# Weight preparation with three staging tiles and a DRAM copy reused by the second half, mixer output spilled to DRAM, and background work re-paced per phase

A Trainium2 kernel in Tile, reviewed for correctness before it was run.

## The reference

~~~python
import math
import jax
import jax.numpy as jnp
from jax import lax
import numpy as np
D_MODEL = 1024
BATCH = 1
SEQ = 2048
DEPTH = 1
GRID_W = 64
CTX_LEN = 256
N_MIXERS = 4
D_FF = 4 * D_MODEL
N_MOD = 6
EPS = 1e-6
CONV_W = 3
HG_HEAD_DIM = 128
HG_HEADS = D_MODEL // HG_HEAD_DIM
HG_CHUNK = 32
S5_GROUP = 16
S5_GROUPS = D_MODEL // S5_GROUP
S5_STATE = 64
S5_DT_MIN = 1e-3
S5_DT_MAX = 1e-1
NA_HEADS = 16
NA_HEAD_DIM = D_MODEL // NA_HEADS
NA_ROWS = 8
NA_COLS = 16
NA_STRIP = 2 * NA_COLS
kernel_name = 'hybrid_interleaved_dit_block'
def _layers_of(mixer):
    return len(range(mixer, DEPTH, N_MIXERS))
def rmsnorm(x, g):
    xf = x.astype(jnp.float32)
    y = xf * lax.rsqrt(jnp.mean(xf * xf, axis=-1, keepdims=True) + EPS)
    return (y * g.astype(jnp.float32)).astype(x.dtype)
def modulate(h, shift, scale):
    return h * (1 + scale) + shift
def squared_relu_mlp(h, w_in, w_out):
    return jnp.square(jax.nn.relu(h @ w_in)) @ w_out
def depthwise_conv3(u, w):
    return lax.conv_general_dilated(u, w.astype(u.dtype)[:, None, :], window_strides=(1,),
                                    padding=((1, 1),), dimension_numbers=('NWC', 'WIO', 'NWC'),
                                    feature_group_count=u.shape[-1])
def short_gated_conv(h, w_in, conv_w, w_out):
    b_gate, c_gate, v = jnp.split(h @ w_in, 3, axis=-1)
    return (b_gate * depthwise_conv3(c_gate * v, conv_w)) @ w_out
def gla_chunked(q, k, v, log_f, s0):
    bsz, seq, nh, dk = q.shape
    dv = v.shape[-1]
    nc = seq // HG_CHUNK
    def chunks(t):
        return t.reshape(bsz, nc, HG_CHUNK, nh, t.shape[-1]).transpose(1, 0, 3, 2, 4)
    qc, kc, vc = chunks(q.astype(jnp.float32)), chunks(k.astype(jnp.float32)), chunks(v)
    b = jnp.cumsum(chunks(log_f.astype(jnp.float32)), axis=3)
    b_mid = b[:, :, :, HG_CHUNK // 2 - 1:HG_CHUNK // 2]
    b_last = b[:, :, :, -1:]
    scores = jnp.einsum('nbhtk,nbhsk->nbhts', qc * jnp.exp(b - b_mid), kc * jnp.exp(b_mid - b))
    prefix = jnp.tril(jnp.ones((HG_CHUNK, HG_CHUNK), dtype=bool))
    o_intra = jnp.einsum('nbhts,nbhsv->nbhtv', jnp.where(prefix, scores, 0.0), vc)
    q_out = qc * jnp.exp(b)
    k_state = kc * jnp.exp(b_last - b)
    decay_chunk = jnp.exp(b_last[:, :, :, 0, :])
    def step(s, xs):
        q_o, k_s, v_s, a = xs
        o = jnp.einsum('bhtk,bhkv->bhtv', q_o, s)
        s = a[..., None] * s + jnp.einsum('bhtk,bhtv->bhkv', k_s, v_s)
        return s, o
    s_fin, o_inter = lax.scan(step, s0, (q_out, k_state, vc, decay_chunk))
    o = (o_intra + o_inter).transpose(1, 0, 3, 2, 4).reshape(bsz, seq, nh, dv)
    return o, s_fin
def hgrn2_mixer(h_ctx, h_lat, w_in, lower_bound, g_norm, w_out, ctx_out):
    bsz = h_lat.shape[0]
    s0 = jnp.zeros((bsz, HG_HEADS, HG_HEAD_DIM, HG_HEAD_DIM), jnp.float32)
    def heads(t):
        return t.reshape(*t.shape[:2], HG_HEADS, HG_HEAD_DIM)
    def forget(t):
        f = lower_bound + (1 - lower_bound) * jax.nn.sigmoid(t.astype(jnp.float32))
        return heads(1 - f), heads(jnp.log(f))
    def project(h):
        q, inp, gate, f_fwd, f_bwd = jnp.split(h @ w_in, 5, axis=-1)
        return heads(q), heads(inp), gate, forget(f_fwd), forget(f_bwd)
    def flip(t):
        return t[:, ::-1]
    qc, vc, gc, (kcf, lcf), (kcb, lcb) = project(h_ctx)
    ql, vl, gl, (klf, llf), (klb, llb) = project(h_lat)
    oc_f, st_f = gla_chunked(qc, kcf, vc, lcf, s0)
    ol_f, _ = gla_chunked(ql, klf, vl, llf, st_f)
    oc_b, st_b = gla_chunked(flip(qc), flip(kcb), flip(vc), flip(lcb), s0)
    ol_b, _ = gla_chunked(flip(ql), flip(klb), flip(vl), flip(llb), st_b)
    def readout(o, gate):
        o = rmsnorm(o, g_norm.reshape(HG_HEADS, HG_HEAD_DIM))
        o = o.reshape(*o.shape[:2], D_MODEL).astype(gate.dtype)
        return (o * jax.nn.silu(gate)) @ w_out
    y_lat = readout(ol_f + flip(ol_b), gl)
    y_ctx = readout(oc_f + flip(oc_b), gc) if ctx_out else None
    return y_ctx, y_lat
def s5_discretise(lam_re, lam_im, log_dt, b_re, b_im):
    lam_re = jnp.minimum(lam_re.astype(jnp.float32), -1e-4)
    lam_im = lam_im.astype(jnp.float32)
    dt = jnp.exp(log_dt.astype(jnp.float32))[:, None]
    mag = jnp.exp(lam_re * dt)
    a_re, a_im = mag * jnp.cos(lam_im * dt), mag * jnp.sin(lam_im * dt)
    den = lam_re * lam_re + lam_im * lam_im
    f_re = ((a_re - 1) * lam_re + a_im * lam_im) / den
    f_im = (a_im * lam_re - (a_re - 1) * lam_im) / den
    b_re, b_im = b_re.astype(jnp.float32), b_im.astype(jnp.float32)
    bb_re = f_re[..., None] * b_re - f_im[..., None] * b_im
    bb_im = f_re[..., None] * b_im + f_im[..., None] * b_re
    return a_re, a_im, bb_re, bb_im
def s5_scan(bu_re, bu_im, a_re, a_im, init, reverse):
    if init is not None:
        i_re, i_im = init
        first = -1 if reverse else 0
        bu_re = bu_re.at[:, first].add(a_re * i_re - a_im * i_im)
        bu_im = bu_im.at[:, first].add(a_re * i_im + a_im * i_re)
    seq = bu_re.shape[1]
    a_seq_re = jnp.broadcast_to(a_re, (1, seq) + a_re.shape)
    a_seq_im = jnp.broadcast_to(a_im, (1, seq) + a_im.shape)
    def combine(e1, e2):
        a1r, a1i, b1r, b1i = e1
        a2r, a2i, b2r, b2i = e2
        return (a2r * a1r - a2i * a1i, a2r * a1i + a2i * a1r,
                a2r * b1r - a2i * b1i + b2r, a2r * b1i + a2i * b1r + b2i)
    _, _, x_re, x_im = lax.associative_scan(combine, (a_seq_re, a_seq_im, bu_re, bu_im),
                                            axis=1, reverse=reverse)
    return x_re, x_im
def s5_mixer(h_ctx, h_lat, lam_re, lam_im, log_dt, b_re, b_im, c_re, c_im, d_skip, w_glu, ctx_out):
    def grouped(h):
        return h.reshape(*h.shape[:2], S5_GROUPS, S5_GROUP).astype(jnp.float32)
    u_c, u_l = grouped(h_ctx), grouped(h_lat)
    d = d_skip.reshape(S5_GROUPS, S5_GROUP).astype(jnp.float32)
    y_c, y_l = d * u_c, d * u_l
    for direction in range(2):
        reverse = direction == 1
        a_re, a_im, bb_re, bb_im = s5_discretise(lam_re[direction], lam_im[direction],
                                                 log_dt[direction], b_re, b_im)
        cr, ci = c_re[direction].astype(jnp.float32), c_im[direction].astype(jnp.float32)
        def drive(u):
            return (jnp.einsum('bsgc,gnc->bsgn', u, bb_re), jnp.einsum('bsgc,gnc->bsgn', u, bb_im))
        def readout(xr, xi):
            return jnp.einsum('bsgn,gcn->bsgc', xr, cr) - jnp.einsum('bsgn,gcn->bsgc', xi, ci)
        xc_re, xc_im = s5_scan(*drive(u_c), a_re, a_im, None, reverse)
        end = 0 if reverse else -1
        xl_re, xl_im = s5_scan(*drive(u_l), a_re, a_im, (xc_re[:, end], xc_im[:, end]), reverse)
        y_l = y_l + readout(xl_re, xl_im)
        if ctx_out:
            y_c = y_c + readout(xc_re, xc_im)
    def glu(y):
        z = jax.nn.gelu(y.reshape(*y.shape[:2], D_MODEL)).astype(w_glu.dtype)
        val, gate = jnp.split(z @ w_glu, 2, axis=-1)
        return val * jax.nn.sigmoid(gate)
    return (glu(y_c) if ctx_out else None), glu(y_l)
def neighbourhood_attention(h_ctx, h_lat, w_qkv, rpb, w_out, ctx_out):
    bsz, seq, _ = h_lat.shape
    rows = seq // GRID_W
    kr = min(NA_ROWS, rows)
    n_cb = GRID_W // NA_COLS
    n_loc = kr * NA_STRIP
    scale = NA_HEAD_DIM ** -0.5
    def heads(t):
        return t.reshape(*t.shape[:2], NA_HEADS, NA_HEAD_DIM)
    q_l, k_l, v_l = (heads(t) for t in jnp.split(h_lat @ w_qkv, 3, axis=-1))
    k_c, v_c = (heads(t) for t in jnp.split(h_ctx @ w_qkv[:, D_MODEL:], 2, axis=-1))
    r = jnp.arange(rows)
    key_rows = jnp.clip(r - kr // 2, 0, rows - kr)[:, None] + jnp.arange(kr)
    qcol = (jnp.arange(n_cb) * NA_COLS)[:, None] + jnp.arange(NA_COLS)
    key_cols = (jnp.clip(jnp.arange(n_cb) * NA_COLS - NA_COLS // 2, 0, GRID_W - NA_STRIP)[:, None]
                + jnp.arange(NA_STRIP))
    q_start = jnp.clip(qcol - NA_COLS // 2, 0, GRID_W - NA_COLS)[..., None]
    kcol = key_cols[:, None, :]
    in_win = jnp.tile((kcol >= q_start) & (kcol < q_start + NA_COLS), (1, 1, kr))
    dr = key_rows - r[:, None] + (NA_ROWS - 1)
    dc = jnp.clip(kcol - qcol[..., None], 1 - NA_COLS, NA_COLS - 1) + (NA_COLS - 1)
    bias = rpb[:, dr[:, None, None, :, None], dc[None, :, :, None, :]]
    bias = bias.reshape(NA_HEADS, rows, n_cb, NA_COLS, n_loc).astype(jnp.float32)
    def gather(t):
        g = t.reshape(bsz, rows, GRID_W, NA_HEADS, NA_HEAD_DIM)
        g = g[:, key_rows[:, None, :, None], key_cols[None, :, None, :]]
        return g.reshape(bsz, rows, n_cb, n_loc, NA_HEADS, NA_HEAD_DIM)
    q_b = q_l.reshape(bsz, rows, n_cb, NA_COLS, NA_HEADS, NA_HEAD_DIM)
    k_win, v_win = gather(k_l), gather(v_l)
    s_loc = jnp.einsum('brjqhd,brjkhd->bhrjqk', q_b, k_win).astype(jnp.float32) * scale + bias
    s_loc = jnp.where(in_win, s_loc, -jnp.inf)
    s_ctx = jnp.einsum('brjqhd,bkhd->bhrjqk', q_b, k_c).astype(jnp.float32) * scale
    p = jax.nn.softmax(jnp.concatenate([s_loc, s_ctx], axis=-1), axis=-1).astype(v_l.dtype)
    o = (jnp.einsum('bhrjqk,brjkhd->brjqhd', p[..., :n_loc], v_win)
         + jnp.einsum('bhrjqk,bkhd->brjqhd', p[..., n_loc:], v_c))
    y_lat = o.reshape(bsz, seq, D_MODEL) @ w_out
    y_ctx = None
    if ctx_out:
        q_c = heads(h_ctx @ w_qkv[:, :D_MODEL])
        s_cc = jnp.einsum('bqhd,bkhd->bhqk', q_c, k_c).astype(jnp.float32) * scale
        p_cc = jax.nn.softmax(s_cc, axis=-1).astype(v_c.dtype)
        o_c = jnp.einsum('bhqk,bkhd->bqhd', p_cc, v_c)
        y_ctx = o_c.reshape(bsz, h_ctx.shape[1], D_MODEL) @ w_out
    return y_ctx, y_lat
def setup_inputs(seed: int = 0) -> dict:
    key = jax.random.key(seed)
    keys = iter(jax.random.split(key, 32))
    f32 = jnp.float32
    def normal(shape, std):
        return jax.random.normal(next(keys), shape, f32) * std
    n_a, n_b, n_c, n_d = (_layers_of(m) for m in range(N_MIXERS))
    d = D_MODEL
    lam_shape = (n_c, 2, S5_GROUPS, S5_STATE)
    return {
        'x': normal((BATCH, SEQ, d), 1.0),
        'c': normal((BATCH, d), 1.0),
        'ctx': normal((BATCH, CTX_LEN, d), 1.0),
        'c_ctx': normal((d,), 1.0),
        'ada_w': normal((DEPTH, d, N_MOD * d), 0.5 * d ** -0.5),
        'ada_b': normal((DEPTH, N_MOD * d), 0.02),
        'norm_gains': 1.0 + normal((DEPTH, 4, d), 0.02),
        'mlp_w_in': normal((DEPTH, d, D_FF), d ** -0.5),
        'mlp_w_out': normal((DEPTH, D_FF, d), D_FF ** -0.5),
        'sc_w_in': normal((n_a, d, 3 * d), d ** -0.5),
        'sc_conv': normal((n_a, CONV_W, d), CONV_W ** -0.5),
        'sc_w_out': normal((n_a, d, d), d ** -0.5),
        'hg_w_in': normal((n_b, d, 5 * d), d ** -0.5),
        'hg_lower_bound': normal((DEPTH, d), 0.1),
        'hg_norm': 1.0 + normal((n_b, d), 0.02),
        'hg_w_out': normal((n_b, d, d), d ** -0.5),
        's5_lam_re': -0.5 + normal(lam_shape, 0.01),
        's5_lam_im': math.pi * jnp.arange(S5_STATE, dtype=f32) + normal(lam_shape, 0.01),
        's5_log_dt': jax.random.uniform(next(keys), (n_c, 2, S5_GROUPS), f32,
                                        math.log(S5_DT_MIN), math.log(S5_DT_MAX)),
        's5_b_re': normal((n_c, S5_GROUPS, S5_STATE, S5_GROUP), (2 * S5_GROUP) ** -0.5),
        's5_b_im': normal((n_c, S5_GROUPS, S5_STATE, S5_GROUP), (2 * S5_GROUP) ** -0.5),
        's5_c_re': normal((n_c, 2, S5_GROUPS, S5_GROUP, S5_STATE), (2 * S5_STATE) ** -0.5),
        's5_c_im': normal((n_c, 2, S5_GROUPS, S5_GROUP, S5_STATE), (2 * S5_STATE) ** -0.5),
        's5_d': normal((n_c, d), 1.0),
        's5_w_glu': normal((n_c, d, 2 * d), d ** -0.5),
        'na_w_qkv': normal((n_d, d, 3 * d), d ** -0.5),
        'na_rpb': normal((n_d, NA_HEADS, 2 * NA_ROWS - 1, 2 * NA_COLS - 1), 0.1),
        'na_w_out': normal((n_d, d, d), d ** -0.5),
    }
def reference(x, c, ctx, c_ctx, ada_w, ada_b, norm_gains, mlp_w_in, mlp_w_out,
              sc_w_in, sc_conv, sc_w_out, hg_w_in, hg_lower_bound, hg_norm, hg_w_out,
              s5_lam_re, s5_lam_im, s5_log_dt, s5_b_re, s5_b_im, s5_c_re, s5_c_im, s5_d, s5_w_glu,
              na_w_qkv, na_rpb, na_w_out):
    lb_all = jnp.cumsum(jax.nn.softmax(hg_lower_bound.astype(jnp.float32), axis=0), axis=0)
    lb_all = lb_all - lb_all[0]
    h_lat, h_ctx = x, ctx
    for i in range(DEPTH):
        kind, j = i % N_MIXERS, i // N_MIXERS
        ctx_out = i < DEPTH - 1
        mod_lat = [m[:, None, :] for m in jnp.split(jax.nn.silu(c) @ ada_w[i] + ada_b[i], N_MOD, axis=-1)]
        mod_ctx = jnp.split(jax.nn.silu(c_ctx) @ ada_w[i] + ada_b[i], N_MOD, axis=-1)
        g_pre, g_post, g_pre_ff, g_post_ff = norm_gains[i]
        a_lat = modulate(rmsnorm(h_lat, g_pre), mod_lat[0], mod_lat[1])
        a_ctx = modulate(rmsnorm(h_ctx, g_pre), mod_ctx[0], mod_ctx[1]) if (ctx_out or kind != 0) else None
        if kind == 0:
            y_lat = short_gated_conv(a_lat, sc_w_in[j], sc_conv[j], sc_w_out[j])
            y_ctx = short_gated_conv(a_ctx, sc_w_in[j], sc_conv[j], sc_w_out[j]) if ctx_out else None
        elif kind == 1:
            y_ctx, y_lat = hgrn2_mixer(a_ctx, a_lat, hg_w_in[j], lb_all[i], hg_norm[j], hg_w_out[j], ctx_out)
        elif kind == 2:
            y_ctx, y_lat = s5_mixer(a_ctx, a_lat, s5_lam_re[j], s5_lam_im[j], s5_log_dt[j], s5_b_re[j],
                                    s5_b_im[j], s5_c_re[j], s5_c_im[j], s5_d[j], s5_w_glu[j], ctx_out)
        else:
            y_ctx, y_lat = neighbourhood_attention(a_ctx, a_lat, na_w_qkv[j], na_rpb[j], na_w_out[j], ctx_out)
        h_lat = h_lat + mod_lat[2] * rmsnorm(y_lat.astype(h_lat.dtype), g_post)
        if ctx_out:
            h_ctx = h_ctx + mod_ctx[2] * rmsnorm(y_ctx.astype(h_ctx.dtype), g_post)
        f_lat = squared_relu_mlp(modulate(rmsnorm(h_lat, g_pre_ff), mod_lat[3], mod_lat[4]), mlp_w_in[i], mlp_w_out[i])
        h_lat = h_lat + mod_lat[5] * rmsnorm(f_lat.astype(h_lat.dtype), g_post_ff)
        if ctx_out:
            f_ctx = squared_relu_mlp(modulate(rmsnorm(h_ctx, g_pre_ff), mod_ctx[3], mod_ctx[4]), mlp_w_in[i], mlp_w_out[i])
            h_ctx = h_ctx + mod_ctx[5] * rmsnorm(f_ctx.astype(h_ctx.dtype), g_post_ff)
    return h_lat
_drawn_inputs = setup_inputs
def setup_inputs(seed=0):
    import zlib
    import numpy as np
    out = dict(_drawn_inputs(seed))
    spreads = {}
    factors = {'norm_gains': 3.828}
    for name, (base, spread) in spreads.items():
        noise = np.random.default_rng([zlib.crc32(name.encode()), seed]).standard_normal(out[name].shape)
        drawn = base * np.exp(spread * noise) if base else spread * noise
        out[name] = jnp.asarray(drawn.astype(out[name].dtype))
    for name, factor in factors.items():
        out[name] = (out[name] * factor).astype(out[name].dtype)
    return out
~~~

## The kernel before

This version passed the check below.

~~~python
from contextlib import ExitStack
import numpy as _np
import concourse.bass as bass
import concourse.tile as tile
from concourse import mybir
from concourse._compat import with_exitstack
F32 = mybir.dt.float32
F32R = mybir.dt.float32r
AF = mybir.ActivationFunctionType
ALU = mybir.AluOpType
P = 128
D = 1024
SEQ = 2048
DFF = 4096
KT = D // P
KP = KT // 2
TB = 512
NS = SEQ // (2 * TB)
NCH = DFF // D
EPS = 1e-6
PRODUCTS = (("a", "11", "11"), ("b", "S1", "T1"), ("a", "S2", "T2"), ("c", "12", "21"), ("a", "S3", "T3"),
            ("b", "S4", "22"), ("a", "22", "T4"))
TARGETS = ((0, 0, True), (1, 1, True), (0, 1, True), (0, 0, False), (1, 1, False), (0, 1, False), (1, 0, True))
@with_exitstack
def conv_block_kernel(ctx: ExitStack, tc: tile.TileContext, xt, c, cols, ada, w_sci, w_sco, w_in, w_out, out):
    nc = tc.nc
    const = ctx.enter_context(tc.tile_pool(name="const", bufs=1))
    work = ctx.enter_context(tc.tile_pool(name="work", bufs=2))
    psum = ctx.enter_context(tc.tile_pool(name="psum", bufs=1, space=bass.MemoryType.PSUM))
    dram = ctx.enter_context(tc.tile_pool(name="dram", bufs=1, space=bass.MemoryType.DRAM))
    bufs = {"ts": 38, "wf": 4, "wr": 8, "st": 4}
    def pair(name, tag="ts", dtype=F32):
        return work.tile([P, 2, TB], dtype, tag=tag, bufs=bufs[tag], name=name)
    def dram_pair(name):
        return dram.tile([P, 2, TB], F32, name=name)
    def load(src, name, tag="ts"):
        t = pair(name, tag)
        nc.sync.dma_start(t, src)
        return t
    c_sb = pair("c_sb", "st").rearrange("p s n -> p (s n)")
    nc.sync.dma_start(c_sb, bass.AP(tensor=c.tensor, offset=c.offset, ap=[[0, P], [1, D]]))
    cols_sb = const.tile([P, 13, KT], F32, name="cols_sb")
    nc.sync.dma_start(cols_sb, cols)
    gain_sb, adab_sb, convw_sb = cols_sb[:, 0:4], cols_sb[:, 4:10], cols_sb[:, 10:13]
    onesf = const.tile([P, P], F32, name="onesf")
    nc.vector.memset(onesf, 1.0)
    ones = const.tile([P, P], F32R, name="ones")
    nc.vector.tensor_copy(ones, onesf)
    silu = const.tile([P, D], F32, name="silu")
    nc.scalar.activation(silu, c_sb, AF.Sigmoid)
    nc.vector.tensor_mul(silu, silu, c_sb)
    warm = const.tile([P, 1], F32, name="warm")
    nc.scalar.activation(warm, silu[:, 0:1], AF.Abs_reciprocal_sqrt)
    sb1 = const.tile([P, 2, KT], F32, name="sb1")
    nc.vector.tensor_scalar(sb1, adab_sb[:, 1:5:3, :], 1.0, None, op0=ALU.add)
    mods = const.tile([P, 6, KT], F32, name="mods")
    sh1, sc1, G2, sh2, sc2, G5 = (mods[:, m] for m in range(6))
    edge = const.tile([P, 3, KT], F32, name="edge")
    def split(hi, lo, src):
        nc.scalar.copy(hi, src)
        nc.vector.tensor_sub(lo, src, hi.bitcast(F32))
    def halves(src, name, tag):
        hi, lo = pair(f"{name}_hi", tag, F32R), pair(f"{name}_lo", tag, F32R)
        split(hi, lo, src)
        return hi, lo
    def lone(src, name, tag):
        t = pair(name, tag, F32R)
        split(t[:, 0], t[:, 1], src)
        return t
    def one(res, name, t):
        res[name] = t[:, 0], t[:, 1]
    def two(res, names, tiles):
        for i, n in enumerate(names):
            res[n] = tuple(t[:, i] for t in tiles)
    def weights(src, name, res):
        x0, x2, x3 = (pair(f"{name}_x{i}", "wf") for i in (0, 2, 3))
        nc.sync.dma_start(x0, src[:, 0:2])
        nc.sync.dma_start(x3[:, 1], src[:, 3])
        nc.sync.dma_start(x2[:, 0], src[:, 2])
        yield
        x1 = pair(f"{name}_x1", "wf")
        nc.vector.tensor_add(x1[:, 0], x0[:, 1], x3[:, 1])
        nc.vector.tensor_sub(x1[:, 1], x1[:, 0], x0[:, 0])
        one(res, "11", lone(x0[:, 0], f"{name}_11", "wr"))
        two(res, ("S1", "S2"), halves(x1, f"{name}_s12", "wr"))
        yield
        nc.vector.tensor_sub(x2[:, 1], x0[:, 0], x0[:, 1])
        nc.vector.tensor_sub(x3[:, 0], x2[:, 0], x1[:, 1])
        yield
        two(res, ("12", "S3"), halves(x2, f"{name}_12", "wr"))
        yield
        two(res, ("S4", "22"), halves(x3, f"{name}_22", "wr"))
        yield
    def feature_tiles(name):
        return [pair(f"{name}_y{i}") for i in (0, 2, 3)]
    def load_source(y, src0, src1):
        nc.sync.dma_start(y[0], src0)
        nc.sync.dma_start(y[1][:, 0], src1[:, 0])
        nc.sync.dma_start(y[2][:, 0], src1[:, 1])
    def features(y, name, to=None):
        steps = features_steps(y, name, to)
        while True:
            try:
                next(steps)
            except StopIteration as end:
                return end.value
    def features_steps(y, name, to=None):
        y0, y2, y3 = y
        y1 = pair(f"{name}_y1")
        nc.vector.tensor_sub(y1[:, 0], y0[:, 1], y0[:, 0])
        nc.vector.tensor_sub(y2[:, 1], y3[:, 0], y0[:, 1])
        nc.vector.tensor_sub(y1[:, 1], y3[:, 0], y1[:, 0])
        nc.vector.tensor_sub(y3[:, 1], y2[:, 0], y1[:, 1])
        tiles = [lone(y0[:, 0], f"{name}_11", "ts")]
        if to:
            store_part(to, tiles, 0)
        for i, x in enumerate((y1, y2, y3)):
            yield
            tiles += halves(x, f"{name}_{i}", "ts")
            if to:
                store_part(to, tiles, 2 * i + 1)
                store_part(to, tiles, 2 * i + 2)
        return None if to else of_tiles(tiles)
    def store_part(to, tiles, i):
        nc.sync.dma_start(to[i], tiles[i].bitcast(F32))
    def of_tiles(tiles):
        res = {}
        one(res, "11", tiles[0])
        for i, names in enumerate((("T1", "T2"), ("21", "T3"), ("22", "T4"))):
            two(res, names, tiles[1 + 2 * i:3 + 2 * i])
        return res
    def feature_store(name):
        return [[dram_pair(f"{name}_{kp}_{i}") for i in range(7)] for kp in range(KP)]
    def load_features(store, name):
        tiles = [[None] * 7 for _ in range(KP)]
        for group in ((0,), (1, 2), (3, 4), (5, 6)):
            for kp in range(KP):
                for i in group:
                    t = tiles[kp][i] = pair(f"{name}{kp}_{i}", "ts", F32R)
                    nc.gpsimd.dma_start(t, store[kp][i].bitcast(F32R))
        return [of_tiles(x) for x in tiles]
    def product(a, b, e, name, add, between):
        banks = {}
        for m, ((bank, an, bn), (i, j, first)) in enumerate(zip(PRODUCTS, TARGETS)):
            new = bank not in banks
            if new:
                banks[bank] = psum.tile([P, TB], F32, tag="acc", bufs=6, name=f"{name}_{bank}")
            ps = banks[bank]
            for kp in range(KP):
                cs = slice(kp * P, (kp + 1) * P)
                (lh, ll), (rh, rl) = a[an], b[kp][bn]
                for n, (l, r) in enumerate(((lh, rh), (lh, rl), (ll, rh))):
                    nc.tensor.matmul(ps, l[:, cs], r, start=new and kp == 0 and n == 0,
                                     stop=kp == KP - 1 and n == 2, skip_group_check=True)
            dst = e[1 + j][:, 0] if i and len(e) == 3 else e[i][:, j]
            with tc.high_priority():
                if first and not add:
                    nc.scalar.copy(dst, ps)
                else:
                    nc.vector.tensor_add(dst, ps, dst)
            between(m)
    class RootMean:
        def __init__(self, name):
            self.name, self.acc, self.eps = name, None, EPS * D / P
        def add(self, *src):
            sq = pair(f"{self.name}_sq", "st")
            for i, x in enumerate(src):
                nc.scalar.activation(sq[:, i] if len(src) == 2 else sq, x, AF.Square)
            if self.acc is None:
                self.acc = sq
            elif self.eps:
                nc.vector.scalar_tensor_tensor(self.acc, sq, self.eps, self.acc, op0=ALU.add, op1=ALU.add)
                self.eps = 0
            else:
                nc.vector.tensor_add(self.acc, self.acc, sq)
        def rows(self):
            hi, lo = halves(self.acc, self.name, "st")
            ps = psum.tile([P, 2, TB], F32, tag="tp", bufs=1, name=f"{self.name}_ps")
            for i in range(2):
                nc.tensor.matmul(ps[:, i], ones, hi[:, i], start=True, stop=False)
                nc.tensor.matmul(ps[:, i], ones, lo[:, i], start=False, stop=True)
            r, v = pair(f"{self.name}_r", "st"), pair(f"{self.name}_v", "st")
            nc.scalar.activation(r, ps, AF.Abs_reciprocal_sqrt, scale=1.0 / D)
            nc.vector.scalar_tensor_tensor(v, ps, -0.5 / D, r, op0=ALU.mult, op1=ALU.mult)
            nc.vector.tensor_mul(v, v, r)
            nc.vector.scalar_tensor_tensor(r, v, 1.5, r, op0=ALU.add, op1=ALU.mult)
            return r
    def modulate(y, k, r, sc, sh):
        for t, rr, j in ((y[0], r, k), (y[1][:, 0], r[:, 0], k + KP), (y[2][:, 0], r[:, 1], k + KP)):
            nc.vector.scalar_tensor_tensor(t, t, sc[:, j:j + 1], rr, op0=ALU.mult, op1=ALU.mult)
            nc.scalar.activation(t, t, AF.Identity, bias=sh[:, j:j + 1])
    def mod_sum(m, j):
        t = pair(f"ada{m}_{j}", "st").rearrange("p s n -> p (s n)")
        nc.sync.dma_start(t, ada[m, j])
        nc.vector.scalar_tensor_tensor(t, t, 1.0, silu, op0=ALU.mult, op1=ALU.mult, accum_out=mods[:, m, j:j + 1])
    def mod_first(j):
        for m in range(2):
            mod_sum(m, j)
        s = slice(j, j + 1)
        nc.vector.tensor_add(sh1[:, s], sh1[:, s], adab_sb[:, 0, s])
        nc.vector.scalar_tensor_tensor(sc1[:, s], sc1[:, s], sb1[:, 0, s], gain_sb[:, 0, s], op0=ALU.add, op1=ALU.mult)
    def mod_rest():
        for m in (2, 4, 3, 5):
            for j in range(KT):
                mod_sum(m, j)
                yield
            d = mods[:, m]
            if m == 3:
                nc.vector.tensor_add(d, d, adab_sb[:, 3])
            elif m == 4:
                nc.vector.tensor_add(d, d, sb1[:, 1])
                nc.vector.tensor_mul(d, d, gain_sb[:, 2])
            else:
                nc.vector.tensor_add(d, d, adab_sb[:, m])
                nc.vector.tensor_mul(d, d, gain_sb[:, 1 if m == 2 else 3])
    class Unit:
        before = then = None
        flush = False
        rate = 1
        def __init__(self, name, src, feats, tiles, add=False, after=None):
            self.name, self.src, self.feats, self.tiles, self.add, self.after = name, src, feats, tiles, add, after
    units = []
    sets = {}
    x_store = {1: feature_store("ax")}
    g_store = [feature_store(f"gs{s}") for s in range(NS)]
    m_store = [feature_store(f"ms{s}") for s in range(NS)]
    h_store = [[feature_store(f"hs{s}_{ch}") for ch in range(NCH)] for s in range(NS)]
    g_buf = [dram_pair(f"gb{k}") for k in range(KT)]
    h_buf = [[dram_pair(f"hb{s}_{k}") for k in range(KT)] for s in range(NS)]
    background = []
    def fetch(key, store):
        return lambda: sets.__setitem__(key, load_features(store, key[0]))
    state = {}
    def conv_after(s, jp, part):
        def run(e):
            state[part] = e
            if part == 1:
                for i in range(2):
                    nc.vector.tensor_mul(state[1][i], state[0][i], state[1][i])
                if s == 1:
                    first_block(jp, state[1])
                return
            if part != 2:
                return
            cc, u, b = state[0], state[1], state[2]
            flat = lambda t: t.rearrange("p s n -> p (s n)")
            n = 2 * TB
            for i in range(2):
                j = jp + KP * i
                t, uf, bf = flat(cc[i]), flat(u[i]), flat(b[i])
                w = [convw_sb[:, m, j:j + 1] for m in range(3)]
                nc.scalar.activation(t, uf, AF.Identity, scale=w[1])
                nc.vector.scalar_tensor_tensor(t[:, 1:n], uf[:, 0:n - 1], w[0], t[:, 1:n], op0=ALU.mult, op1=ALU.add)
                nc.vector.scalar_tensor_tensor(t[:, 0:n - 1], uf[:, 1:n], w[2], t[:, 0:n - 1], op0=ALU.mult,
                                               op1=ALU.add)
                if s == 1:
                    nc.vector.scalar_tensor_tensor(t[:, 0:1], edge[:, 0, j:j + 1], w[0], t[:, 0:1], op0=ALU.mult,
                                                   op1=ALU.add)
                else:
                    nc.vector.tensor_copy(edge[:, 0, j:j + 1], uf[:, n - 1:n])
                    nc.vector.tensor_copy(edge[:, 1, j:j + 1], bf[:, n - 1:n])
                if s == 0 or i == 0:
                    nc.vector.tensor_mul(t, t, bf)
                if s == 0:
                    nc.sync.dma_start(g_buf[j], cc[i])
            if s == 1:
                y = [cc[0], pair(f"g1_{jp}_y2"), pair(f"g1_{jp}_y3")]
                for h in range(2):
                    nc.vector.tensor_mul(y[1 + h][:, 0], cc[1][:, h], b[1][:, h])
                features(y, f"g{s}_{jp}", g_store[s][jp])
        return run
    def first_block(jp, u):
        y = feature_tiles(f"g0_{jp}")
        load_source(y, g_buf[jp], g_buf[jp + KP])
        for i, last in enumerate((y[0][:, 1, TB - 1:TB], y[2][:, 0, TB - 1:TB])):
            j = jp + KP * i
            x = edge[:, 2, j:j + 1]
            nc.vector.scalar_tensor_tensor(x, u[i][:, 0, 0:1], convw_sb[:, 2, j:j + 1], edge[:, 1, j:j + 1],
                                           op0=ALU.mult, op1=ALU.mult)
            nc.vector.tensor_add(last, last, x)
        features(y, f"g0_{jp}", g_store[0][jp])
    y_of = [{} for _ in range(NS)]
    ss_of = [None] * NS
    def new_pairs(name, js):
        return lambda: [pair(f"{name}_{j}") for j in js]
    def out_after(s, jp):
        def run(e):
            if jp == 0:
                ss_of[s] = RootMean(f"ry{s}")
            for i in range(2):
                y_of[s][jp + KP * i] = e[i]
                ss_of[s].add(e[i])
            if jp == KP - 1:
                background.append(residual(s))
        return run
    def residual(s):
        y = y_of[s]
        r = ss_of[s].rows()
        ss = RootMean(f"rh{s}")
        for k in range(KT):
            x = load(xt[s, k], f"xr{s}_{k}")
            nc.vector.scalar_tensor_tensor(y[k], y[k], G2[:, k:k + 1], r, op0=ALU.mult, op1=ALU.mult)
            nc.vector.tensor_add(x, y[k], x)
            ss.add(x)
            nc.gpsimd.dma_start(h_buf[s][k], x)
            yield
        r = ss.rows()
        yield
        for kp in range(KP):
            y = feature_tiles(f"hm{s}_{kp}")
            load_source(y, h_buf[s][kp], h_buf[s][kp + KP])
            modulate(y, kp, r, sc2, sh2)
            yield
            for _ in features_steps(y, f"m{s}_{kp}", m_store[s][kp]):
                yield
    def hidden_after(s, ch, kp):
        def run(e):
            for t in (e[0], e[1][:, 0], e[2][:, 0]):
                nc.scalar.activation(t, t, AF.Relu)
                nc.scalar.activation(t, t, AF.Square)
            features(e, f"h{s}_{ch}_{kp}", h_store[s][ch][kp])
        return run
    f_of = [{} for _ in range(NS)]
    def f_tiles(s, ch, jp):
        def get():
            if ch == 0:
                for j in (jp, jp + KP):
                    f_of[s][j] = pair(f"f{s}_{j}")
            return [f_of[s][j] for j in (jp, jp + KP)]
        return get
    def f_after(s, ch, jp):
        def run(e):
            if ch < NCH - 1:
                return
            if jp == 0:
                ss_of[s] = RootMean(f"rf{s}")
            for t in e:
                ss_of[s].add(t)
            if jp == KP - 1:
                background.append(finish(s))
        return run
    def finish(s):
        r = ss_of[s].rows()
        for k in range(KT):
            h = load(h_buf[s][k], f"hr{s}_{k}")
            f = f_of[s][k]
            nc.vector.scalar_tensor_tensor(f, f, G5[:, k:k + 1], r, op0=ALU.mult, op1=ALU.mult)
            nc.vector.tensor_add(h, f, h)
            nc.gpsimd.dma_start(out[s, k], h)
            yield
    phases = []
    for s in range(NS):
        phases.append((("a", s), [Unit(f"c{s}_{jp}_{m}", w_sci[jp, m], ("a", s),
                                       new_pairs("cvb"[m] + f"{s}_{jp}", range(2)), after=conv_after(s, jp, m))
                                  for jp in range(KP) for m in range(3)]))
    for s in range(NS):
        phases.append((("g", s), [Unit(f"y{s}_{jp}", w_sco[jp], ("g", s),
                                       new_pairs(f"y{s}", (jp, jp + KP)), after=out_after(s, jp))
                                  for jp in range(KP)]))
    for s in range(NS):
        phases.append((("m", s), [Unit(f"hid{s}_{ch}_{kp}", w_in[ch, kp], ("m", s),
                                       lambda n=f"hid{s}_{ch}_{kp}": feature_tiles(n), after=hidden_after(s, ch, kp))
                                  for ch in range(NCH) for kp in range(KP)]))
        for ch in range(NCH):
            phases.append((("h", s, ch), [Unit(f"f{s}_{ch}_{jp}", w_out[jp, ch], ("h", s, ch),
                                               f_tiles(s, ch, jp), add=ch > 0, after=f_after(s, ch, jp))
                                          for jp in range(KP)]))
    stores = {("a", 1): x_store[1]}
    for s in range(NS):
        stores["g", s], stores["m", s] = g_store[s], m_store[s]
        for ch in range(NCH):
            stores["h", s, ch] = h_store[s][ch]
    for i, (key, us) in enumerate(phases[:-1]):
        nxt = phases[i + 1][0]
        if key[0] == "g":
            us[-1].then = fetch(nxt, stores[nxt])
            us[-1].flush = key[1] == 1
        else:
            us[-1].before = fetch(nxt, stores[nxt])
    units = [u for _, us in phases for u in us]
    def x_features(s, to=None):
        ss = RootMean(f"rx{s}")
        ys = {}
        for kp in range(KP):
            y = ys[kp] = feature_tiles(f"x{s}_{kp}")
            load_source(y, xt[s, kp], xt[s, kp + KP])
            ss.add(y[0])
            ss.add(y[1][:, 0], y[2][:, 0])
            yield
        r = ss.rows()
        yield
        sets["a", s] = []
        for kp in range(KP):
            if s == 0:
                mod_first(kp)
                mod_first(kp + KP)
            y = ys[kp]
            modulate(y, kp, r, sc1, sh1)
            yield
            sets["a", s].append((yield from features_steps(y, f"a{s}_{kp}", to and to[kp])))
    def x_rest(s, to):
        ss = RootMean(f"rx{s}")
        for k in range(KT):
            t = load(xt[s, k], f"x{s}_{k}")
            ss.add(t)
            yield
        r = ss.rows()
        yield
        for kp in range(KP):
            y = feature_tiles(f"xm{s}_{kp}")
            load_source(y, xt[s, kp], xt[s, kp + KP])
            modulate(y, kp, r, sc1, sh1)
            yield
            yield from features_steps(y, f"a{s}_{kp}", to[kp])
    def step(n):
        while n and background:
            try:
                next(background[0])
                n -= 1
            except StopIteration:
                background.pop(0)
    for _ in x_features(0):
        pass
    background += [x_rest(1, x_store[1]), mod_rest()]
    ws = [{} for _ in units]
    makers = [weights(u.src, f"w{u.name}", w) for u, w in zip(units, ws)]
    makers.append(iter(()))
    for _ in range(4):
        next(makers[0])
    for i, u in enumerate(units):
        own, ahead = makers[i:i + 2]
        next(ahead, None)
        def between(m):
            if m == 0:
                next(own, None)
            if m == 1 and u.before:
                u.before()
            if m in (2, 3, 5):
                next(ahead, None)
            else:
                step(u.rate)
        e = u.tiles()
        product(ws[i], sets[u.feats], e, u.name, u.add, between)
        u.after(e)
        if u.flush:
            step(10000)
        if u.then:
            u.then()
    step(10000)
_INS = ["xt", "c", "cols", "ada", "w_sci", "w_sco", "w_in", "w_out"]
def _layout(i):
    sci = i["sc_w_in"][0].reshape(KT, P, 3, KT, P)[:, :, [1, 2, 0]]
    return {
        "xt": i["x"][0].T.reshape(KT, P, NS, 2, TB).transpose(2, 0, 1, 3, 4),
        "w_sci": sci.reshape(2, KP, P, 3, 2, KP, P).transpose(5, 3, 2, 0, 4, 1, 6).reshape(KP, 3, P, 4, TB),
        "w_sco": i["sc_w_out"][0].reshape(2, KP, P, 2, KP, P).transpose(4, 2, 0, 3, 1, 5).reshape(KP, P, 4, TB),
        "w_in": i["mlp_w_in"][0].reshape(2, KP, P, NCH, 2, KP, P).transpose(3, 5, 2, 0, 4, 1, 6)
                 .reshape(NCH, KP, P, 4, TB),
        "w_out": i["mlp_w_out"][0].reshape(NCH, 2, KP, P, 2, KP, P).transpose(5, 0, 3, 1, 4, 2, 6)
                  .reshape(KP, NCH, P, 4, TB),
        "c": i["c"],
        "cols": _np.concatenate([i["norm_gains"][0], i["ada_b"][0].reshape(6, D), i["sc_conv"][0]])
                   .reshape(13, KT, P).transpose(2, 0, 1),
        "ada": i["ada_w"][0].T.reshape(6, KT, P, D),
    }
def kernel(**inputs):
    import concourse.bacc as _bacc
    import concourse.tile as _tile
    from concourse.bass_utils import run_bass_kernel_spmd as _run
    nc = _bacc.Bacc("TRN2", target_bir_lowering=False, num_devices=1, dynamic_dma_scratch_size=1024)
    laid = _layout({k: _np.asarray(v) for k, v in inputs.items()
                    if k in ("x", "c", "ada_w", "ada_b", "norm_gains", "mlp_w_in", "mlp_w_out", "sc_w_in", "sc_conv",
                             "sc_w_out")})
    arrays, args = {}, []
    for name in _INS:
        a = _np.ascontiguousarray(laid[name])
        arrays[f"in_{name}_dram"] = a
        args.append(nc.dram_tensor(f"in_{name}_dram", a.shape, F32, kind="ExternalInput").ap())
    args.append(nc.dram_tensor("out_0_dram", (NS, KT, P, 2, TB), F32, kind="ExternalOutput").ap())
    with _tile.TileContext(nc, schedule_with_timeline_sim=True) as tc:
        conv_block_kernel(tc, *args)
    r = _run(nc, [arrays], core_ids=[0])
    y = _np.asarray(r.results[0]["out_0_dram"])
    return y.transpose(0, 3, 4, 1, 2).reshape(1, SEQ, D)
~~~

## The change

The change shortens weight preparation: two DMAs and three staging tiles per unit replace three DMAs and four. The split output-projection weights made for sequence half 0 are kept in DRAM, and half 1 reloads them instead of computing them again. Mixer outputs go to `y_buf`, so SBUF no longer holds eight of them, and `residual(1)` can run behind the MLP of half 0. A per-phase `rate` spreads background steps evenly over a unit's seven products.

~~~diff
--- before.py
+++ after.py
@@ -71,27 +71,47 @@
         res[name] = t[:, 0], t[:, 1]
     def two(res, names, tiles):
         for i, n in enumerate(names):
             res[n] = tuple(t[:, i] for t in tiles)
-    def weights(src, name, res):
-        x0, x2, x3 = (pair(f"{name}_x{i}", "wf") for i in (0, 2, 3))
+    WEIGHTS = ("11",), ("S1", "S2"), ("12", "22"), ("S3", "S4")
+    def weights(src, name, res, to=None):
+        x0, xa = (pair(f"{name}_x{i}", "wf") for i in range(2))
         nc.sync.dma_start(x0, src[:, 0:2])
-        nc.sync.dma_start(x3[:, 1], src[:, 3])
-        nc.sync.dma_start(x2[:, 0], src[:, 2])
-        yield
-        x1 = pair(f"{name}_x1", "wf")
-        nc.vector.tensor_add(x1[:, 0], x0[:, 1], x3[:, 1])
-        nc.vector.tensor_sub(x1[:, 1], x1[:, 0], x0[:, 0])
-        one(res, "11", lone(x0[:, 0], f"{name}_11", "wr"))
-        two(res, ("S1", "S2"), halves(x1, f"{name}_s12", "wr"))
-        yield
-        nc.vector.tensor_sub(x2[:, 1], x0[:, 0], x0[:, 1])
-        nc.vector.tensor_sub(x3[:, 0], x2[:, 0], x1[:, 1])
-        yield
-        two(res, ("12", "S3"), halves(x2, f"{name}_12", "wr"))
-        yield
-        two(res, ("S4", "22"), halves(x3, f"{name}_22", "wr"))
-        yield
+        nc.sync.dma_start(xa, src[:, 2:4])
+        yield
+        xs = pair(f"{name}_xs", "wf")
+        nc.vector.tensor_add(xs[:, 0], x0[:, 1], xa[:, 1])
+        nc.vector.tensor_sub(xs[:, 1], xs[:, 0], x0[:, 0])
+        tiles = [lone(x0[:, 0], f"{name}_11", "wr")]
+        one(res, "11", tiles[0])
+        tiles += halves(xs, f"{name}_s12", "wr")
+        two(res, WEIGHTS[1], tiles[1:3])
+        yield
+        nc.vector.tensor_sub(xs[:, 0], x0[:, 0], x0[:, 1])
+        nc.vector.tensor_sub(xs[:, 1], xa[:, 0], xs[:, 1])
+        yield
+        tiles += halves(xa, f"{name}_a2", "wr")
+        two(res, WEIGHTS[2], tiles[3:5])
+        yield
+        tiles += halves(xs, f"{name}_s34", "wr")
+        two(res, WEIGHTS[3], tiles[5:7])
+        if to:
+            for i in range(7):
+                store_part(to, tiles, i)
+        yield
+    def weights_again(src, name, res):
+        tiles = []
+        for i, n in enumerate((0, 3, 0, 2, 2)):
+            for _ in range(n):
+                t = pair(f"{name}_{len(tiles)}", "wr", F32R)
+                nc.gpsimd.dma_start(t, src[len(tiles)].bitcast(F32R))
+                tiles.append(t)
+            if i == 1:
+                one(res, "11", tiles[0])
+            if n:
+                k = {1: 1, 3: 2, 4: 3}[i]
+                two(res, WEIGHTS[k], tiles[-2:])
+            yield
     def feature_tiles(name):
         return [pair(f"{name}_y{i}") for i in (0, 2, 3)]
     def load_source(y, src0, src1):
         nc.sync.dma_start(y[0], src0)
@@ -215,9 +235,10 @@
                 nc.vector.tensor_mul(d, d, gain_sb[:, 1 if m == 2 else 3])
     class Unit:
         before = then = None
         flush = False
-        rate = 1
+        rate = 0
+        keep = again = None
         def __init__(self, name, src, feats, tiles, add=False, after=None):
             self.name, self.src, self.feats, self.tiles, self.add, self.after = name, src, feats, tiles, add, after
     units = []
     sets = {}
@@ -225,8 +246,10 @@
     g_store = [feature_store(f"gs{s}") for s in range(NS)]
     m_store = [feature_store(f"ms{s}") for s in range(NS)]
     h_store = [[feature_store(f"hs{s}_{ch}") for ch in range(NCH)] for s in range(NS)]
     g_buf = [dram_pair(f"gb{k}") for k in range(KT)]
+    y_buf = [[dram_pair(f"yb{s}_{k}") for k in range(KT)] for s in range(NS)]
+    wy_store = [[dram_pair(f"wys{jp}_{i}") for i in range(7)] for jp in range(KP)]
     h_buf = [[dram_pair(f"hb{s}_{k}") for k in range(KT)] for s in range(NS)]
     background = []
     def fetch(key, store):
         return lambda: sets.__setitem__(key, load_features(store, key[0]))
@@ -278,32 +301,36 @@
             nc.vector.scalar_tensor_tensor(x, u[i][:, 0, 0:1], convw_sb[:, 2, j:j + 1], edge[:, 1, j:j + 1],
                                            op0=ALU.mult, op1=ALU.mult)
             nc.vector.tensor_add(last, last, x)
         features(y, f"g0_{jp}", g_store[0][jp])
-    y_of = [{} for _ in range(NS)]
     ss_of = [None] * NS
     def new_pairs(name, js):
         return lambda: [pair(f"{name}_{j}") for j in js]
     def out_after(s, jp):
         def run(e):
-            if jp == 0:
+            if s == 0 and jp == 0:
                 ss_of[s] = RootMean(f"ry{s}")
             for i in range(2):
-                y_of[s][jp + KP * i] = e[i]
-                ss_of[s].add(e[i])
+                if s == 0:
+                    ss_of[s].add(e[i])
+                nc.sync.dma_start(y_buf[s][jp + KP * i], e[i])
             if jp == KP - 1:
                 background.append(residual(s))
         return run
     def residual(s):
-        y = y_of[s]
+        if s == 1:
+            ss_of[s] = RootMean(f"ry{s}")
+            for k in range(KT):
+                ss_of[s].add(load(y_buf[s][k], f"ys{s}_{k}"))
+                yield
         r = ss_of[s].rows()
         ss = RootMean(f"rh{s}")
         for k in range(KT):
-            x = load(xt[s, k], f"xr{s}_{k}")
-            nc.vector.scalar_tensor_tensor(y[k], y[k], G2[:, k:k + 1], r, op0=ALU.mult, op1=ALU.mult)
-            nc.vector.tensor_add(x, y[k], x)
+            y, x = load(y_buf[s][k], f"yr{s}_{k}"), load(xt[s, k], f"xr{s}_{k}")
+            nc.vector.scalar_tensor_tensor(y, y, G2[:, k:k + 1], r, op0=ALU.mult, op1=ALU.mult)
+            nc.vector.tensor_add(x, y, x)
             ss.add(x)
-            nc.gpsimd.dma_start(h_buf[s][k], x)
+            nc.sync.dma_start(h_buf[s][k], x)
             yield
         r = ss.rows()
         yield
         for kp in range(KP):
@@ -345,9 +372,9 @@
             h = load(h_buf[s][k], f"hr{s}_{k}")
             f = f_of[s][k]
             nc.vector.scalar_tensor_tensor(f, f, G5[:, k:k + 1], r, op0=ALU.mult, op1=ALU.mult)
             nc.vector.tensor_add(h, f, h)
-            nc.gpsimd.dma_start(out[s, k], h)
+            nc.sync.dma_start(out[s, k], h)
             yield
     phases = []
     for s in range(NS):
         phases.append((("a", s), [Unit(f"c{s}_{jp}_{m}", w_sci[jp, m], ("a", s),
@@ -376,8 +403,15 @@
             us[-1].then = fetch(nxt, stores[nxt])
             us[-1].flush = key[1] == 1
         else:
             us[-1].before = fetch(nxt, stores[nxt])
+    rates = {"a": 3, "m": 3, "h": 1}
+    for key, us in phases:
+        for jp, u in enumerate(us):
+            u.rate = rates.get(key[0], 0)
+            if key[0] == "g":
+                u.rate = 8 * key[1]
+                u.keep, u.again = (wy_store[jp], None) if key[1] == 0 else (None, wy_store[jp])
     units = [u for _, us in phases for u in us]
     def x_features(s, to=None):
         ss = RootMean(f"rx{s}")
         ys = {}
@@ -422,9 +456,10 @@
     for _ in x_features(0):
         pass
     background += [x_rest(1, x_store[1]), mod_rest()]
     ws = [{} for _ in units]
-    makers = [weights(u.src, f"w{u.name}", w) for u, w in zip(units, ws)]
+    makers = [weights_again(u.again, f"w{u.name}", w) if u.again else weights(u.src, f"w{u.name}", w, u.keep)
+              for u, w in zip(units, ws)]
     makers.append(iter(()))
     for _ in range(4):
         next(makers[0])
     for i, u in enumerate(units):
@@ -436,15 +471,14 @@
             if m == 1 and u.before:
                 u.before()
             if m in (2, 3, 5):
                 next(ahead, None)
-            else:
-                step(u.rate)
+            step(u.rate * (m + 1) // 7 - u.rate * m // 7)
         e = u.tiles()
         product(ws[i], sets[u.feats], e, u.name, u.add, between)
-        u.after(e)
         if u.flush:
             step(10000)
+        u.after(e)
         if u.then:
             u.then()
     step(10000)
 _INS = ["xt", "c", "cols", "ada", "w_sci", "w_sco", "w_in", "w_out"]
~~~

## The check

The check is the build for the chip, then a run in the instruction-level simulator with its race detector on. The run must end, and the outputs must be finite and agree with the reference within bounds. The ways it can end:

A. it passes
B. a data race: two accesses to the same memory (SBUF, PSUM or DRAM) that nothing orders, a PSUM bank conflict among them
C. a semaphore race: a wait that different increments can meet, or an increment or clear that is not ordered with a wait and can change what the wait sees
D. deadlock or hang: instructions wait on each other for ever, whether the build finds the cycle, the simulator stops, or the run times out
E. NaN or inf turns up in an output or on the way
F. wrong values: finite, but they differ from the reference by more than the check allows
G. a read of memory that was never written or still holds another tile's data, or an access out of bounds
H. the build refuses the kernel: no space, an operand or instruction that the hardware rules do not allow, or a check of the builder such as low-precision accumulation
I. the chip stops the program with an error

## The review, before the run

**Weight algebra: safe.** `xs` holds S1 = w1+w3 and S2 = S1-w0, and is split. It is then overwritten with S3 = w0-w1 and S4 = w2-S2; the second subtraction reads `xs[:, 1]` before replacing it. `xa` gives "12" and "22". `WEIGHTS` matches the tile order in both makers, and the five yields keep their places.

**"wr", 8 slots, 7 per unit: safe.** At `between(2)` three tiles are wanted, with one spare and three freed by products 0–2. At `between(5)` two are wanted and S3/S4 are free. The last two follow product 6, the last reader of "12"/"22". The `keep` stores come at `between(0)` of their own unit.

**"wf", 4 slots, 3 per unit: safe.** `x0` was last read a unit earlier.

**`wy_store`: safe.** `wy_store[jp]` is written in unit y0_jp and first read after that in program order. The F32/F32R bitcasts repeat those of `load_features`.

**Background counts.**
- `x_rest` has 25 yields. The first 11 units of a0 give 33 steps, so it ends before `fetch(("a",1))`.
- `mod_rest` has 32 yields and ends inside a1, before G2, sc2 or G5 is used.
- `residual(0)` has 25 yields against 32 steps in g1, and the flush follows.
- `residual(1)` has 33 yields against 48 steps in m0, so `m_store[1]` is ready long before it is fetched.

**"st" and PSUM: safe.** Half 1's sum of squares moved into `residual(1)`, so it does not hold "st" slots beside `residual(0)`. PSUM use is unchanged.

**"ts", 38 slots: the place to distrust.** A feature set takes 28. In a0 a background tile may want a 39th slot during a part-2 unit. That only stalls, because `conv_after(0, jp, 2)` needs no new "ts" tile and later frees six. In m0, 28 + 3 for the unit + 5 for background is 36. In g1 `y_buf` removes the old pressure.

Phase m1 is different. At the end of h(0,3) the m1 set (28) is loaded and the eight `f_of[0]` tiles are still live: 36. `finish(0)` is queued by `f_after` with no flush, so its first step falls in unit hid1_0_0.

The rate is 3, and `step(u.rate * (m + 1) // 7 - u.rate * m // 7)` yields 0, 0, 1, 0, 1, 0, 1 for m = 0..6. So the first step comes at m = 2.

Before that, product 0 first writes `e[0]` (slot 37). Product 1 has target (1, 1), so it first writes `e[2]` (slot 38). At m = 2 `finish` runs `h = load(h_buf[s][k], ...)` and needs a 39th slot.

What could free one:
- An `f` tile dies only after `nc.vector.tensor_add(h, f, h)`, which needs that load.
- All 28 set tiles are used by every one of the 16 hid units.
- `e[0]` and `e[2]` die only in `features`, which writes a new "ts" tile `y1`. `e[1]`, first written at m = 6, also needs a slot.

Each possible release waits on the blocked load itself or on a "ts" first write that comes after it. First writes of a tag keep program order, so the load cannot move ahead of `e[2]`. Even if the later writes could pass the load, no slot is free for them.

The old pacing stepped at m = 0 and m = 1. `e[0]` took slot 37, `hr0` took 38, and then both `f` 0 and `hr0` were freed before `e[2]` came. That fitted exactly; the new pacing loses it. The builder should find the slot cycle.

**Races and numerics: no concern.** Tile orders the DRAM tiles, moving stores from gpsimd to sync is harmless, and the arithmetic is the same but for the order in which half 1's sum of squares is added up.

Chances: A 0.07, B 0.01, C 0.005, D 0.88, E 0.005, F 0.01, G 0.01, H 0.01, I 0.00.

Forecast: D.

## The result

The version deadlocked.

~~~text
DeadlockException: Deadlock detected!
Tile hr0_0_10862 (needed by I-10863, InstDMACopy from kernel.py::38) is waiting for a slot of tag 'ts' of pool 'work' (bufs=38); all of that tag's slots are held by f0_0_8646, f0_1_8766, f0_2_8886, f0_3_9006, f0_4_8647, f0_5_8767, f0_6_8887, f0_7_9007, hid1_0_0_y0_10789, hid1_0_0_y3_10791, m0_0_10641, m0_1_10649, m0_2_10651, m0_3_10665, m0_4_10667, m0_5_10681, m0_6_10683, m1_0_10643, m1_1_10653, m1_2_10655, m1_3_10669, m1_4_10671, m1_5_10685, m1_6_10687, m2_0_10645, m2_1_10657, m2_2_10659, m2_3_10673, m2_4_10675, m2_5_10689, m2_6_10691, m3_0_10647, m3_1_10661, m3_2_10663, m3_3_10677, m3_4_1067 [cut]
Tile whid1_0_2_a2_hi_11083 (needed by I-11085, InstTensorCopy from kernel.py::60) is waiting for a slot of tag 'wr' of pool 'work' (bufs=8); all of that tag's slots are held by whid1_0_1_a2_hi_10914, whid1_0_1_a2_lo_10915, whid1_0_1_s12_hi_10843, whid1_0_1_s12_lo_10844, whid1_0_1_s34_hi_10990, whid1_0_1_s34_lo_10991, whid1_0_2_s12_hi_11027, whid1_0_2_s12_lo_11028.
Tile whid1_0_3_xs_11190 (needed by I-11191, InstTensorTensor from kernel.py::82) is waiting for a slot of tag 'wf' of pool 'work' (bufs=4); all of that tag's slots are held by whid1_0_2_x1_10970, whid1_0_2_xs_11021, whid1_0_3_x0_11138, whid1_0_3_x1_11139.
If the tiles on a line above must be live at the same time, raise bufs= for their tag or give some of them another tag.
  line 514, in kernel: with _tile.TileContext(nc, schedule_with_timeline_sim=True) as tc:
~~~

## The repair

A later version passed the same check. Against the failing version:

~~~diff
--- before.py
+++ after.py
@@ -248,6 +248,7 @@
     h_store = [[feature_store(f"hs{s}_{ch}") for ch in range(NCH)] for s in range(NS)]
     g_buf = [dram_pair(f"gb{k}") for k in range(KT)]
     y_buf = [[dram_pair(f"yb{s}_{k}") for k in range(KT)] for s in range(NS)]
+    f_buf = [dram_pair(f"fb{k}") for k in range(KT)]
     wy_store = [[dram_pair(f"wys{jp}_{i}") for i in range(7)] for jp in range(KP)]
     h_buf = [[dram_pair(f"hb{s}_{k}") for k in range(KT)] for s in range(NS)]
     background = []
@@ -361,8 +362,10 @@
                 return
             if jp == 0:
                 ss_of[s] = RootMean(f"rf{s}")
-            for t in e:
+            for i, t in enumerate(e):
                 ss_of[s].add(t)
+                if s == 0:
+                    nc.sync.dma_start(f_buf[jp + KP * i], t)
             if jp == KP - 1:
                 background.append(finish(s))
         return run
@@ -370,7 +373,7 @@
         r = ss_of[s].rows()
         for k in range(KT):
             h = load(h_buf[s][k], f"hr{s}_{k}")
-            f = f_of[s][k]
+            f = f_of[s][k] if s else load(f_buf[k], f"fr{k}")
             nc.vector.scalar_tensor_tensor(f, f, G5[:, k:k + 1], r, op0=ALU.mult, op1=ALU.mult)
             nc.vector.tensor_add(h, f, h)
             nc.sync.dma_start(out[s, k], h)
~~~

## Which parts matter

Each of these was run through the same check:

- only the part of the repair at lines 251 to 251 (from `wy_store = [[dram_pair(f"wys{jp}_{i}") for i in range(7)] for jp in ra`) of the failing version: deadlocked, as before
- the repair without its part at lines 364 to 366 (from `for t in e:`) of the failing version: produced NaN or inf ("NonfiniteError: fb0_471 has 131072 nan elements, 100%")
- the repair without its part at lines 373 to 373 (from `f = f_of[s][k]`) of the failing version: deadlocked, as before

## Why

The fault is a slot cycle in tag "ts" of pool "work" (38 slots), at the start of unit hid1_0_0.

The holders, in code order:
- The eight tiles `f0_0` to `f0_7` are first written in the units of chunk 0 of half 0. They stay live until `finish(0)` has read them.
- Unit f0_3_3 runs `u.before()` at m = 1, which `us[-1].before = fetch(nxt, stores[nxt])` had set. That loads the 28 tiles of ("m", 1), which all 16 hid units of half 1 read. The total is 36.
- After its products, unit f0_3_3 runs `background.append(finish(s))`. No flush follows, so `finish(0)` starts in hid1_0_0.
- Product 0 of hid1_0_0 first writes `e[0]` (y0), slot 37. Product 1 has target (1, 1) and first writes `e[2]` (y3), slot 38.

The waiter comes next. The new line `step(u.rate * (m + 1) // 7 - u.rate * m // 7)` with rate 3 gives 0, 0, 1, 0, 1, 0, 1. The first step of `finish(0)` therefore falls at m = 2. There `h = load(h_buf[s][k], f"hr{s}_{k}")` wants slot 39, and this is the message's `hr0_0_10862`. The message names eight f0 tiles, y0, y3 and the m tiles. The list is cut inside m3, but 8 + 2 + 28 is 38.

No holder can leave first. `f0_0` goes after `nc.vector.tensor_add(h, f, h)`, which needs the blocked load, and the other f tiles go later still. y0 and y3 go in `features`, which writes new "ts" tiles after y2 is written at m = 6. The set goes with the last hid unit.

The old pacing stepped at m = 0 and m = 1. At m = 0 `hr0_0` took slot 38, and it and `f0_0` left before y3 was needed.

The "wr" and "wf" lines of the message name weights of later units. The products of hid1_0_1 can be copied out only into "ts" tiles whose first write comes after `hr0_0`. The two waits follow from the first one and are not separate faults.

**The repair.** The line `f = f_of[s][k] if s else load(f_buf[k], f"fr{k}")` removes the deadlock. Half 0's f tiles no longer have a reader in `finish`, so they can die once their squares and stores are done. At m = 2 the count becomes 28 + 2 + `hr` + `fr` = 32.

The runs of parts agree:
- The `f_buf` declaration alone deadlocks as before.
- With the stores but without this line the kernel still deadlocks, because `finish` still reads `f_of`.
- Without the stores the build gets through, and the simulator reports 131072 NaN elements in fb0. That is 128 × 2 × 512, the whole unwritten tile. The stores in `f_after` are what make the values right.

This cures the fault and does not only silence the check. The price is eight stores and eight loads of 512 KiB. Half 1 keeps `f_of`, and no feature set is fetched after its last phase.

The new weight makers, `wy_store`, `y_buf`, the moves from gpsimd to sync and the swap of flush and `after` all remain in the passing version. So does the new pacing; the others neither move the first step of `finish(0)` nor hold a "ts" slot of this cycle.

**Not settled.** Restoring a step at m = 0 for hid1_0_0 might also pass; not run. Raising `bufs` to 39 does not fit as the tags stand: 55 tiles of 4 KiB plus about 5.4 KiB for `silu`, `ones`, `onesf` and `cols_sb` exceed the 224 KiB per partition that the Trainium skill's SBUF page gives (not run).

## On a chip

The build raises `DeadlockException` while scheduling, so no program reaches a chip. If the same order were forced on hardware, the load would wait for ever; the Trainium skill's page on debugging hangs lists an unsatisfiable set of dependencies among the causes of a hang. Nothing shown ran it there.

## The review in hindsight

The review was right in letter and place. The deciding step was to evaluate the new pacing expression for rate 3, "yields 0, 0, 1, 0, 1, 0, 1 for m = 0..6", and to set it against the slots already taken: 28 for the set, eight for `f_of[0]`, then `e[0]` and `e[2]`. The message, as far as it is printed, names those holders, with y0 and y3 of hid1_0_0, and the waiter `hr0_0`.

It also asked of every holder what would release it, and found each release behind the blocked load itself or a later "ts" first write. That separates a deadlock from a stall, the distinction it drew for phase a0. Its comparison with the old pacing explains why the earlier version fitted in 38 slots at this point.

It called the "wr" and "wf" tags safe although both appear in the message. The passing version leaves those tags and the makers unchanged, so that verdict stands.

## What to carry to other kernels

When a change moves the points at which background work is interleaved, count the live tiles of each shared tag at every such point, above all where one phase's results overlap the next phase's prefetched set. A later first step can be worse than an earlier one if that step is what frees slots. For each holder at a full tag, name the instruction that releases it and see whether that instruction sits behind the blocked first write. Spilling to DRAM cures this only if the late reader reads the DRAM copy: the stores alone still deadlocked, and the reload alone read NaN.
